# A change to a kernel

A Trainium2 kernel in Tile for eight cores. Each change is traced through the code before it is run; then its result is given, and at the end why.

## The inputs

From the reference program:

~~~python
D_MODEL = 1024
BATCH = 1
SEQ = 256
DEPTH = 1
HG_HEADS = 4
HG_DK = 128
HG_DV = 128
HG_KEY_WIDTH = HG_HEADS * HG_DK
HG_WIDTH = HG_HEADS * HG_DV
HG_CHUNK = 64
MB_HEADS = 8
MB_DH = 64
MB_WIDTH = MB_HEADS * MB_DH
MB_BLOCK = 256
MB_TOPK = 3
MB_QCHUNK = 16
REL_BUCKETS = 32
REL_MAX_DIST = 128
N_GROUPS = 4
EXPERTS_PER_GROUP = 8
N_EXPERTS = N_GROUPS * EXPERTS_PER_GROUP
TOP_K = 2
EXPERT_HIDDEN = 512
MOE_BLOCK = 128
DN_ALPHA = (2.0 * DEPTH) ** 0.25
DN_BETA = (8.0 * DEPTH) ** -0.25
NORM_EPS = 1e-5
IN_SIZES = (HG_KEY_WIDTH, HG_KEY_WIDTH, HG_WIDTH, HG_WIDTH, MB_WIDTH, MB_WIDTH, MB_WIDTH, D_MODEL, D_MODEL)
IN_COLS = sum(IN_SIZES)
kernel_name = 'hybrid_hgrn2_moba_hmoe_block'
_drawn_inputs = setup_float32
def setup_float32(seed: int = 0) -> dict:
    key = jax.random.key(0)
    ks = jax.random.split(key, 20)
    f32 = jnp.float32
    L = DEPTH
    def normal(k, shape, std):
        return jax.random.normal(k, shape, f32) * std
    col_scale = jnp.concatenate([jnp.full((n,), s, f32) for n, s in
                                 zip(IN_SIZES, (1.0, 1.0, DN_BETA, 1.0, 1.0, 1.0, DN_BETA, 1.0, 1.0))])
    return {
        'x': normal(ks[0], (BATCH, SEQ, D_MODEL), 1.0),
        'w_in': normal(ks[1], (L, D_MODEL, IN_COLS), D_MODEL ** -0.5) * col_scale,
        'b_in': normal(ks[2], (L, IN_COLS), 0.02),
        'lb_logits': normal(ks[3], (L + 1, HG_KEY_WIDTH), 0.5),
        'hg_norm_g': 1.0 + normal(ks[4], (L, HG_WIDTH), 0.1),
        'rel_bias': normal(ks[5], (REL_BUCKETS, MB_HEADS), 0.5),
        'w_proj_a': normal(ks[6], (L, HG_WIDTH, D_MODEL), DN_BETA * HG_WIDTH ** -0.5),
        'w_proj_b': normal(ks[7], (L, MB_WIDTH, D_MODEL), DN_BETA * MB_WIDTH ** -0.5),
        'w_out': normal(ks[8], (L, D_MODEL, D_MODEL), DN_BETA * D_MODEL ** -0.5),
        'ln1_g': 1.0 + normal(ks[9], (L, D_MODEL), 0.1),
        'ln1_b': normal(ks[10], (L, D_MODEL), 0.02),
        'w_group': normal(ks[11], (L, D_MODEL, N_GROUPS), D_MODEL ** -0.5),
        'b_group': normal(ks[12], (L, N_GROUPS), 0.01),
        'w_expert': normal(ks[13], (L, D_MODEL, N_EXPERTS), D_MODEL ** -0.5),
        'b_expert': normal(ks[14], (L, N_EXPERTS), 0.01),
        'w_gate_up': normal(ks[15], (L, N_EXPERTS, D_MODEL, 2 * EXPERT_HIDDEN), D_MODEL ** -0.5),
        'w_down': normal(ks[16], (L, N_EXPERTS, EXPERT_HIDDEN, D_MODEL), DN_BETA * EXPERT_HIDDEN ** -0.5),
        'ln2_g': 1.0 + normal(ks[17], (L, D_MODEL), 0.1),
        'ln2_b': normal(ks[18], (L, D_MODEL), 0.02),
    }
def setup_float32(seed=0):
    import zlib
    import numpy as np
    out = dict(_drawn_inputs(seed))
    spreads = {}
    factors = {'b_in': 4.448,
     'lb_logits': 6.653,
     'hg_norm_g': 3.82,
     'rel_bias': 4.593,
     'b_group': 15.424,
     'b_expert': 22.48,
     'ln2_b': 2.925}
    for name, (base, spread) in spreads.items():
        noise = np.random.default_rng([zlib.crc32(name.encode()), seed]).standard_normal(out[name].shape)
        drawn = base * np.exp(spread * noise) if base else spread * noise
        out[name] = __import__('jax').numpy.asarray(drawn.astype(out[name].dtype))
    for name, factor in factors.items():
        out[name] = (out[name] * factor).astype(out[name].dtype)
    return out
def setup_inputs():
    return {k: jnp.asarray(v).astype(jnp.bfloat16) for k, v in setup_float32(0).items()}
~~~

## The kernel

This version passes the check below.

~~~python
import contextlib
import math
import ml_dtypes
import numpy as np
import concourse.bass as bass
from concourse import mybir
BF = mybir.dt.bfloat16
F32 = mybir.dt.float32
ALU = mybir.AluOpType
ACTF = mybir.ActivationFunctionType
AX = mybir.AxisListType
ALPHA = 2.0 ** 0.25
EPS = 1e-5
LEVELS = (64, 32, 16, 8, 4, 2, 1)
CAP = 64
DEPTH = 4
N0, N1, N2, N3 = 6, 7, 4, 3
N4 = 48 - N0 - N1 - N2 - N3
GROUPS = [list(range(8))]
def input_shard_spec():
    A = ("core_a", "core_b", "hbm")
    return {
        "w_gate_up": (None, A, None, None),
        "w_down": (None, A, None, None),
        "w_out": (None, A, None),
        "w_proj_a": (None, None, A),
        "w_proj_b": (None, None, A),
    }
def _bucket(d):
    if d < 16:
        return d
    v = np.float32(np.log(np.float32(d) / np.float32(16))) / np.float32(math.log(128 / 16)) * np.float32(16)
    return min(16 + int(np.float32(v)), 31)
def _tables():
    cols, off = [], {}
    def put(name, arr):
        off[name] = sum(c.shape[1] for c in cols)
        cols.append(arr.reshape(128, -1).astype(np.float32))
    mk = np.zeros((32, 6, 32))
    for l, h in enumerate(LEVELS[2:]):
        for s in range(32):
            for t in range(32):
                if s // (2 * h) == t // (2 * h) and s % (2 * h) < h <= t % (2 * h):
                    mk[s, l, t] = 1
    mk[:, 5, :] = np.eye(32)
    put("mask", np.tile(mk.reshape(32, 192), (4, 1)))
    sel = np.zeros((128, 2, 2, 16))
    for r in range(128):
        for ql in range(2):
            sel[r, ql, ql, r % 16] = 1
    put("sel", sel)
    st = np.zeros((128, 128))
    for m in range(128):
        for n in range(128):
            if m // 64 == n // 64 and m % 16 == n % 16:
                st[m, n] = 1.0 / 1024
    put("seltok", st)
    oh = np.zeros((128, 384))
    for i in range(384):
        if i >= 128:
            oh[_bucket(i - 128), i] = 1
        else:
            oh[32, i] = -1e30
    put("oh", oh[:, ::-1])
    rw = np.zeros((128, 128))
    for m in range(128):
        rw[m // 16, m] = 1
    put("rows", rw)
    return np.concatenate(cols, 1).astype(ml_dtypes.bfloat16), off
def kernel(tc, ins, outs):
    nc = tc.nc
    out = outs[0]
    V, S, G, T, Q = nc.vector, nc.scalar, nc.gpsimd, nc.tensor, nc.sync
    tab, off = _tables()
    NT = tab.shape[1]
    tab_d = nc.inline_tensor(tab, name="k_tab")
    SYNC = mybir.DependencyInfo(mybir.DependencyClass.Sync, mybir.DependencyReason.DATA)
    def dep(a, b, why):
        tc.add_manual_dep(a.ins, b.ins.name, SYNC, reason=why)
    with (
        tc.tile_pool(name="w", bufs=1) as wp,
        tc.tile_pool(name="s", bufs=1) as sp,
        tc.tile_pool(name="ps", bufs=8, space=bass.MemoryType.PSUM) as pp,
        tc.tile_pool(name="dr", bufs=1, space=bass.MemoryType.DRAM) as dp,
    ):
        def sb(name, shape, dt=F32, tag=None):
            return sp.tile(shape, dt, name=name, tag=tag or name)
        def psf(name):
            return pp.tile([128, 512], F32, name=name, tag="ps")
        def psb(name):
            return pp.tile([128, 1024], BF, name=name, tag="ps")
        with contextlib.ExitStack() as ctx:
            hgA = sb("hgA", [128, 8, 128], BF)
            mbA = sb("mbA", [128, 4, 256], BF)
            p1r = sb("p1r", [128, 2, 1024], BF)
            x1n = sb("x1n", [128, 8, 256], BF)
            cA = sb("cA", [128, 2, 32])
            p2r = sb("p2r", [128, 2, 1024], BF)
            x2n = sb("x2n", [128, 8, 256], BF)
            recvs = [hgA, mbA, p1r, x1n, cA, p2r, x2n]
            ctx.enter_context(tc.manual_schedule())
            cc = ctx.enter_context(tc.collective(replica_groups=GROUPS, shared_outs=[r[:] for r in recvs], sems=10))
            se = cc.sems
            def xchg(k, dst, src, **kw):
                inc = cc.remote_dma_broadcast_einops(dst, src, remote_sem=se[k], **kw)
                cc.wait_inc(se[k], inc, acquire=[dst])
            S.preload_act_table_set("natural_log_exp_and_others")
            x = sb("x", [128, 2, 1024], BF)
            cst = sb("cst", [128, NT], BF)
            wi = wp.tile([128, 8, 960], BF, name="wi")
            bi = sb("bi", [1, 960], BF)
            ones = sb("ones", [128, 512], BF)
            xsrc = ins["x"][0].rearrange("(a p) d -> p a d", p=128)
            win = ins["w_in"][0]
            loads = []
            def paced(o, i, lag=3):
                c = Q.dma_start(out=o, in_=i)
                if len(loads) >= lag:
                    dep(c, loads[-lag], "keep the queues short")
                loads.append(c)
            def load_t(eng, name, w):
                eng.dma_start(out=cst[:, off[name] : off[name] + w], in_=tab_d[:, off[name] : off[name] + w])
            wgu = wp.tile([128, 4, 8, 1024], BF, name="wgu")
            rows = wgu[0:1, 3].rearrange("o k n -> o (k n)")
            lbr, ngr_, bir = rows[:, 0:1024], rows[:, 1024:1536], rows[:, 1536:7168]
            rbf = sb("rbf", [33, 8], BF)
            G.memset(rbf[:], 1.0)
            S.dma_start(out=x[:, 0], in_=xsrc[:, 0])
            Q.dma_start(out=lbr.rearrange("o (s n) -> o s n", s=2), in_=ins["lb_logits"][:, :].unsqueeze(0))
            S.dma_start(out=x[:, 1], in_=xsrc[:, 1])
            Q.dma_start(out=bir, in_=ins["b_in"][0:1, :])
            pq = nc.sync.partition_id()
            S.dma_start(out=rbf[0:32, :], in_=ins["rel_bias"][:, :])
            S.dma_start(out=cst[0:33, off["oh"] : off["oh"] + 512], in_=tab_d[0:33, off["oh"] : off["oh"] + 512])
            S.dma_start(out=ngr_, in_=ins["hg_norm_g"][0:1, :])
            tms = sb("tms", [128, 128])
            G.iota(tms[:], pattern=[[1, 128]], base=0, channel_multiplier=-1, allow_small_or_imprecise_dtypes=True)
            V.memset(ones[:], 1.0)
            ident = sb("ident", [128, 128], BF)
            V.tensor_scalar(ident[:], tms[:], 0.0, None, ALU.is_equal)
            ident = ident[:]
            mown = sb("mown", [128, 8, 128], BF)
            V.tensor_scalar(mown[:, 7], tms[:], 0.0, None, ALU.is_ge)
            for l, h in enumerate(LEVELS):
                c_ = mown[:, 7].rearrange("p (n w) -> p n w", w=2 * h)
                V.tensor_tensor(out=mown[:, l].rearrange("p (n w) -> p n w", w=2 * h), in0=c_, in1=c_[:, :, h - 1 : h].broadcast_to([128, 64 // h, 2 * h]), op=ALU.not_equal)
            pv = nc.vector.partition_id()
            hv = pv // 2
            mprev = sb("mprev", [128, 128], BF)
            ltri = sb("ltri", [128, 128], BF)
            V.tensor_scalar(mprev[:], tms[:], 0.0, None, ALU.is_lt)
            V.tensor_scalar(ltri[:], tms[:], 0.0, None, ALU.is_gt)
            head = pq // 2
            segs, pos = {}, 0
            for name, base, n in (
                ("i", 1024 + head * 128, 128), ("f", 512 + head * 128, 128), ("g", 1536 + head * 128, 128),
                ("q", head * 128, 128), ("v", 3072 + pq * 64, 64), ("mq", 2048 + pq * 64, 64),
                ("mk", 2560 + pq * 64, 64), ("ga", 3584 + pq * 128, 128), ("gb", 4608 + pq * 128, 128),
            ):
                segs[name] = (pos, n, base)
                pos += n
            boff = {"q": 0, "f": 128, "i": 256, "g": 384, "mq": 512, "mk": 576, "v": 640, "ga": 704, "gb": 832}
            def load_w(name):
                p0, n, base = segs[name]
                paced(wi[:, :, p0 : p0 + n], win[:, bass.ds(base, n)].rearrange("(k p) n -> p k n", p=128))
            load_w("f")
            load_w("q")
            Asb = sb("Asb", [128, 128], BF)
            G.memset(Asb[:], 0.0)
            nhalf = sb("nhalf", [128, 1])
            G.memset(nhalf[:], -0.5)
            epsr = sb("epsr", [128, 2])
            G.memset(epsr[:, 0:1], 0.0)
            G.memset(epsr[:, 1:2], EPS)
            par = sb("par", [128, 2])
            G.iota(par[:], pattern=[[1, 2]], base=0, channel_multiplier=0, allow_small_or_imprecise_dtypes=True)
            onef = sb("onef", [1, 128])
            G.memset(onef[:], 1.0)
            lnr = sb("lnr", [8, 4, 256], BF)
            for n, nm_ in enumerate(("ln1_g", "ln1_b", "ln2_g", "ln2_b")):
                ap0 = ins[nm_][0:1, :]
                G.dma_start(out=lnr[:, n, :], in_=bass.AP(ap0.tensor, ap0.offset, [[0, 2], [256, 4], [1, 256]]))
            wr = sb("wr", [128, 4, 2, 36], BF)
            wrg = sb("wrg", [128, 4, 2, 4], BF)
            wre = sb("wre", [128, 4, 2, 32], BF)
            G.dma_start(out=wrg[:].rearrange("p q h e -> p q (h e)"), in_=ins["w_group"][0].rearrange("(q p h) e -> p q (h e)", q=4, h=2))
            G.dma_start(out=wre[:].rearrange("p q h e -> p q (h e)"), in_=ins["w_expert"][0].rearrange("(q p h) e -> p q (h e)", q=4, h=2))
            br = sb("br", [1, 36], BF)
            G.dma_start(out=br[:, 0:4], in_=ins["b_group"][0:1, :])
            G.dma_start(out=br[:, 4:36], in_=ins["b_expert"][0:1, :])
            load_w("mq")
            load_w("mk")
            load_w("i")
            load_w("v")
            load_w("g")
            load_w("ga")
            load_w("gb")
            wpa = wp.tile([128, 4, 128], BF, name="wpa")
            wpb = wp.tile([128, 4, 128], BF, name="wpb")
            wo = wp.tile([128, 1024], BF, name="wo")
            paced(wpa[:], ins["w_proj_a"][0].rearrange("(h p) n -> p h n", p=128))
            paced(wpb[:], ins["w_proj_b"][0].rearrange("(p j) n -> p j n", j=4))
            paced(wo[:], ins["w_out"][0])
            wd = wp.tile([128, 4, 4, 1024], BF, name="wd")
            chunks, parts = [], []
            for e in range(4):
                gu = ins["w_gate_up"][0, e].rearrange("(k p) n -> p k n", p=128)
                dn = ins["w_down"][0, e].rearrange("(k p) n -> p k n", p=128)
                for c in range(8):
                    parts.append((wgu[:, e, c], gu[:, c]))
                for c in range(4):
                    if e < 3:
                        parts.append((wd[:, e, c], dn[:, c]))
                    else:
                        k, n_ = slice(c % 2 * 2, c % 2 * 2 + 2), slice(c // 2 * 512, c // 2 * 512 + 512)
                        parts.append((wd[:, e, k, n_], dn[:, k, n_]))
            def stream(n, after=None):
                for i in range(n):
                    o, s_ = parts[len(chunks)]
                    c = Q.dma_start(out=o, in_=s_)
                    if i == 0 and after is not None:
                        dep(c, after, "leave the queues to the exchange")
                    prev = (loads + chunks)[-DEPTH]
                    dep(c, prev, "pace the weight stream")
                    chunks.append(c)
            stream(N0)
            jf = sb("jf", [128, 1])
            def warm(n):
                pw = psf("pwm")
                for _ in range(n):
                    T.matmul(pw[:], lhsT=ones[:, 0:128], rhs=ones[:], start=True, stop=True)
            warm(4)
            xT = sb("xT", [128, 8, 256], BF)
            def x_t(a):
                for kh in range(2):
                    pt_ = psb("xtp")
                    for k in range(4):
                        kk_ = 4 * kh + k
                        T.transpose(pt_[:, k * 128 : (k + 1) * 128], x[:, a, kk_ * 128 : (kk_ + 1) * 128], ident)
                    eng = V.tensor_copy if kh == 0 else S.copy
                    eng(xT[:, 4 * kh : 4 * kh + 4, a * 128 : (a + 1) * 128], pt_[:, 0:512].rearrange("p (k t) -> p k t", k=4))
            x_t(0)
            lbd = sb("lbd1", [1, 2, 128])
            l0 = lbr[:, bass.ds(hv * 128, 128)]
            l1 = lbr[:, bass.ds(hv * 128 + 512, 128)]
            V.tensor_tensor(out=lbd[:, 0], in0=l1, in1=l0, op=ALU.subtract)
            V.tensor_tensor(out=lbd[:, 1], in0=l0, in1=l1, op=ALU.subtract)
            V.tensor_scalar(lbd[:], lbd[:], 40.0, None, ALU.min)
            rbt = sb("rbt", [33, 1], BF)
            V.tensor_copy(rbt[:], rbf[:, bass.ds(pv, 1)])
            x_t(1)
            xO = sb("xO", [128, 8, 128], BF)
            V.tensor_copy(xO[:], xT[:, :, bass.ds((pv % 2) * 128, 128)])
            for b0, r0, n_, w_, d_ in ((0, 0, 4, 128, hv * 128), (512, 2048, 3, 64, pv * 64), (704, 3584, 2, 128, pv * 128)):
                src_ = bir[:, r0 : r0 + n_ * (512 if r0 < 3584 else 1024)].rearrange("o (s n) -> o s n", s=n_)
                V.tensor_copy(bi[0:1, b0 : b0 + n_ * w_].rearrange("o (s n) -> o s n", s=n_), src_[:, :, bass.ds(d_, w_)])
            V.tensor_copy(jf[:], par[:, bass.ds(pv % 2, 1)])
            ngr = sb("ngr", [1, 128], BF)
            V.tensor_copy(ngr[:], ngr_[:, bass.ds(hv * 128, 128)])
            def proj_tok(o, lhs, name):
                p0, n, _ = segs[name]
                for k in range(8):
                    T.matmul(o, lhsT=lhs[:, k], rhs=wi[:, k, p0 : p0 + n], start=(k == 0), stop=False)
                T.matmul(o, lhsT=ones[0:1, 0:128], rhs=bi[0:1, boff[name] : boff[name] + n], start=False, stop=True)
            def proj_col(o, rhs, name, ntok):
                p0, n, _ = segs[name]
                for k in range(8):
                    T.matmul(o, lhsT=wi[:, k, p0 : p0 + n], rhs=rhs[:, k], start=(k == 0), stop=False)
                T.matmul(o, lhsT=bi[0:1, boff[name] : boff[name] + n], rhs=ones[0:1, 0:ntok], start=False, stop=True)
            x0 = xT[:, :, 0:128]
            x1_ = xT[:, :, 128:256]
            def b2(ap, n):
                return ap.unsqueeze(1).broadcast_to([ap.shape[0], n, ap.shape[1]])
            def fl(ap):
                return ap.rearrange("p a b -> p (a b)")
            BIGE = float(2.0**62)
            S.activation(lbd[:], lbd[:], ACTF.Exp)
            S.activation(lbd[:], lbd[:], ACTF.Ln, bias=1.0)
            S.activation(lbd[:], lbd[:], ACTF.Exp, scale=-1.0)
            warm(1)
            pf = psf("pf")
            proj_tok(pf[:, 128:256], x0, "f")
            proj_tok(pf[:, 0:128], xO, "f")
            ef = sb("ef", [128, 2, 128])
            S.activation(fl(ef[:]), pf[:, 0:256], ACTF.Exp, scale=-1.0)
            V.tensor_scalar(ef[:], ef[:], BIGE, None, ALU.min)
            plb = psf("plb")
            T.matmul(plb[:, 0:256], lhsT=onef[:], rhs=fl(lbd[:]), start=True, stop=True)
            lb_ = plb[:, 0:128]
            oml = sb("oml", [128, 128])
            S.copy(oml[:], plb[:, 128:256])
            ohp = psf("ohp")
            o_ = off["oh"]
            T.matmul(ohp[:, 0:384], lhsT=rbt[:].broadcast_to([33, 128]), rhs=cst[0:33, o_ : o_ + 384], start=True, stop=True)
            png = psf("png")
            T.matmul(png[:, 0:128], lhsT=ones[0:1, 0:128], rhs=ngr[:], start=True, stop=True)
            L1 = sb("L1", [128, 2, 128])
            L2 = sb("L2", [128, 2, 128])
            tl = sb("tl", [128, 2, 128])
            V.tensor_tensor(out=tl[:], in0=ef[:], in1=b2(lb_, 2), op=ALU.mult)
            S.activation(L1[:], ef[:], ACTF.Ln, bias=1.0)
            S.activation(L2[:], tl[:], ACTF.Ln, bias=1.0)
            wrow = sb("wrow", [128, 384], BF)
            V.tensor_copy(wrow[:], ohp[:, 0:384])
            load_t(G, "mask", 192 + 64 + 128)
            tb = sb("tb", [128, 256], BF)
            w0 = wrow[0:1, :]
            G.dma_start(out=tb[:], in_=bass.AP(w0.tensor, w0.offset + 127, [[384, 1], [-1, 128], [1, 256]]))
            pqt = psf("pqt")
            proj_col(pqt[:, 0:128], xO, "q", 128)
            lf = sb("lf", [128, 2, 128])
            lhi = sb("lhi", [128, 2, 128], BF)
            llo = sb("llo", [128, 2, 128], BF)
            V.tensor_tensor(out=lf[:], in0=L2[:], in1=L1[:], op=ALU.subtract)
            V.tensor_copy(lhi[:], lf[:])
            V.tensor_tensor(out=llo[:], in0=lf[:], in1=lhi[:], op=ALU.subtract)
            rf = sb("rf", [128, 2, 128])
            S.activation(rf[:], L1[:], ACTF.Exp, scale=-1.0)
            G.tensor_tensor(out=ef[:], in0=ef[:], in1=b2(oml[:], 2), op=ALU.mult)
            xs = sb("xs", [128, 256], BF)
            xr4 = ins["x"][0].rearrange("(a s p) (q f) -> s a q p f", a=2, s=8, q=4)
            pg_ = nc.gpsimd.partition_id()
            for a in range(2):
                G.dma_start(out=xs[64 * a : 64 * a + 64, :], in_=xr4[bass.ds(pg_, 1), a][0])
            seltok = sb("seltok", [128, 128])
            G.tensor_copy(seltok[:], cst[:, off["seltok"] : off["seltok"] + 128])
            G.tensor_copy(wr[:, :, :, 0:4], wrg[:])
            G.tensor_copy(wr[:, :, :, 4:36], wre[:])
            iota = sb("iota", [128, CAP])
            G.iota(iota[:], pattern=[[1, CAP]], base=-1000, channel_multiplier=0, allow_small_or_imprecise_dtypes=True)
            eq = sb("eq", [128, 128])
            S.activation(eq[:], pqt[:, 0:128], ACTF.Exp, scale=-1.0)
            V.tensor_scalar(eq[:], eq[:], BIGE, None, ALU.min)
            S.activation(eq[:], eq[:], ACTF.Ln, bias=1.0)
            S.activation(eq[:], eq[:], ACTF.Exp, scale=-1.0)
            kb = sb("kb", [128, 2, 128], BF)
            V.tensor_tensor(out=kb[:], in0=ef[:], in1=rf[:], op=ALU.mult)
            qT = sb("qT", [128, 128], BF)
            V.tensor_tensor(out=qT[:], in0=pqt[:, 0:128], in1=eq[:], op=ALU.mult)
            pm = psf("pm")
            proj_col(pm[0:64, 0:256], xT, "mq", 256)
            E = sb("E", [128, 9, 128], BF)
            QE = sb("QE", [128, 8, 128], BF)
            KE = sb("KE", [128, 7, 128], BF)
            for hlf in (1, 0):
                pe = psf("pe")
                for src, st in ((lhi, True), (llo, False)):
                    T.matmul(pe[:], lhsT=src[:, 0], rhs=fl(mown[:, 4 * hlf : 4 * hlf + 4]), start=st, stop=not st)
                S.activation(fl(E[:, 4 * hlf : 4 * hlf + 4]), pe[:], ACTF.Exp)
                if hlf:
                    pk = psb("pk")
                    for a in range(2):
                        T.transpose(pk[:, a * 128 : (a + 1) * 128], kb[:, a], ident)
                    kT = sb("kT", [128, 2, 128], BF)
                    V.tensor_copy(fl(kT[:]), pk[:, 0:256])
            pe = psf("pe")
            for src, st in ((lhi, True), (llo, False)):
                T.matmul(pe[:, 0:128], lhsT=src[:, 1], rhs=mprev[:], start=st, stop=not st)
            S.activation(E[:, 8], pe[:, 0:128], ACTF.Exp)
            proj_col(pm[0:64, 256:512], xT, "mk", 256)
            V.tensor_tensor(out=QE[:, 4:8], in0=E[:, 4:8], in1=b2(qT[:], 4), op=ALU.mult)
            V.tensor_tensor(out=KE[:, 4:7], in0=E[:, 4:7], in1=b2(kT[:, 0], 3), op=ALU.mult)
            V.tensor_tensor(out=QE[:, 0:4], in0=E[:, 0:4], in1=b2(qT[:], 4), op=ALU.mult)
            V.tensor_tensor(out=KE[:, 0:4], in0=E[:, 0:4], in1=b2(kT[:, 0], 4), op=ALU.mult)
            KP = sb("KP", [128, 128], BF)
            V.tensor_tensor(out=KP[:], in0=E[:, 8], in1=kT[:, 1], op=ALU.mult)
            mq = sb("mq", [64, 256], BF)
            mk = sb("mk", [64, 256], BF)
            S.mul(mq[:], pm[0:64, 0:256], 0.125)
            S.copy(mk[:], pm[0:64, 256:512])
            pS = psf("pS")
            for b in range(4):
                sl = slice(32 * b, 32 * b + 32)
                for l in range(6):
                    kl = KE[:, 2 + l, sl] if l < 5 else kT[:, 0, sl]
                    ql = QE[:, 2 + l, sl] if l < 5 else qT[:, sl]
                    T.matmul(pS[sl, l * 32 : l * 32 + 32], lhsT=kl, rhs=ql, start=True, stop=True, tile_position=(0, 32 * b))
            pA = psf("pA")
            T.matmul(pA[:, 0:128], lhsT=KP[:], rhs=QE[:, 7], start=True, stop=True)
            T.matmul(pA[0:64, 192:256], lhsT=KE[:, 0, 0:64], rhs=QE[:, 0, 64:128], start=True, stop=True)
            T.matmul(pA[0:32, 160:192], lhsT=KE[:, 1, 0:32], rhs=QE[:, 1, 32:64], start=True, stop=True)
            T.matmul(pA[64:96, 224:256], lhsT=KE[:, 1, 64:96], rhs=QE[:, 1, 96:128], start=True, stop=True)
            pz = psf("pz")
            T.matmul(pz[:, 0:128], lhsT=mq[:, 0:128], rhs=mk[:, 0:128], start=True, stop=False)
            T.matmul(pz[:, 0:128], lhsT=ident, rhs=tb[:, 128:256], start=False, stop=True)
            T.matmul(pz[:, 128:384], lhsT=mq[:, 128:256], rhs=mk[:], start=True, stop=False)
            T.matmul(pz[:, 128:384], lhsT=ident, rhs=tb[:], start=False, stop=True)
            pi = psf("pi")
            proj_tok(pi[:, 0:128], xO, "i")
            proj_tok(pi[:, 128:256], x0, "i")
            Sm = sb("Sm", [128, 6, 32])
            V.tensor_tensor(out=fl(Sm[:]), in0=pS[:, 0:192], in1=cst[:, off["mask"] : off["mask"] + 192], op=ALU.mult)
            AsT = sb("AsT", [128, 32], BF)
            with nc.allow_low_precision("one nonzero term per sum"):
                V.tensor_reduce(out=AsT[:], in_=Sm[:].rearrange("p a b -> p b a"), axis=AX.X, op=ALU.add)
            nm = sb("nm", [128, 2])
            V.tensor_reduce(out=nm[:, 0:1], in_=pz[:, 0:128], axis=AX.X, op=ALU.max, negate=True)
            V.tensor_reduce(out=nm[:, 1:2], in_=pz[:, 128:384], axis=AX.X, op=ALU.max, negate=True)
            APv = sb("APv", [128, 128], BF)
            S.mul(APv[:], pA[:, 0:128], jf[:])
            S.copy(Asb[0:64, 64:128], pA[0:64, 192:256])
            S.copy(Asb[0:32, 32:64], pA[0:32, 160:192])
            S.copy(Asb[64:96, 96:128], pA[64:96, 224:256])
            for b in range(4):
                sl = slice(32 * b, 32 * b + 32)
                S.copy(Asb[sl, sl], AsT[sl])
            pb = sb("pb", [128, 384], BF)
            rsum = sb("rsum", [128, 2])
            S.activation(pb[:, 0:128], pz[:, 0:128], ACTF.Exp, bias=nm[:, 0:1], accum_out=rsum[:, 0:1])
            S.activation(pb[:, 128:384], pz[:, 128:384], ACTF.Exp, bias=nm[:, 1:2], accum_out=rsum[:, 1:2])
            rr = sb("rr", [128, 2])
            V.reciprocal(rr[:], rsum[:])
            V.tensor_scalar(pb[:, 0:128], pb[:, 0:128], rr[:, 0:1], None, ALU.mult)
            V.tensor_scalar(pb[:, 128:384], pb[:, 128:384], rr[:, 1:2], None, ALU.mult)
            rs_ = sb("rs_", [128, 1])
            vi = sb("vi", [128, 2, 128], BF)
            S.copy(fl(vi[:]), pi[:, 0:256])
            pv_ = psf("pv")
            proj_tok(pv_[:, 0:64], x0, "v")
            proj_tok(pv_[:, 64:128], x1_, "v")
            pg = psf("pg")
            proj_tok(pg[:, 0:128], xO, "g")
            eg = sb("eg", [128, 128])
            S.activation(eg[:], pg[:, 0:128], ACTF.Exp, scale=-1.0)
            po = psf("po")
            T.matmul(po[:, 0:128], lhsT=APv[:], rhs=vi[:, 1], start=True, stop=False)
            T.matmul(po[:, 0:128], lhsT=Asb[:], rhs=vi[:, 0], start=False, stop=True)
            junk = sb("junk", [128, 128])
            ss = sb("ss", [128, 1])
            S.activation(junk[:], po[:, 0:128], ACTF.Square, accum_out=ss[:])
            V.tensor_scalar(eg[:], eg[:], BIGE, None, ALU.min)
            S.activation(eg[:], eg[:], ACTF.Ln, bias=1.0)
            S.activation(eg[:], eg[:], ACTF.Exp, scale=-1.0)
            V.tensor_scalar(ss[:], ss[:], 128 * EPS, None, ALU.add)
            G.tensor_tensor(out=rs_[:], in0=ss[:], in1=nhalf[:], op=ALU.pow)
            mv = sb("mv", [128, 2, 64], BF)
            V.tensor_copy(mv[:].rearrange("t a (j p) -> t a j p", j=4), pv_[:, 0:128].rearrange("t (a p j) -> t a j p", a=2, j=4))
            gg = sb("gg", [128, 128])
            V.tensor_tensor(out=gg[:], in0=pg[:, 0:128], in1=eg[:], op=ALU.mult)
            V.scalar_tensor_tensor(out=gg[:], in0=gg[:], scalar=128**0.5, in1=png[:, 0:128], op0=ALU.mult, op1=ALU.mult)
            on = sb("on", [128, 128], BF)
            V.scalar_tensor_tensor(out=on[:], in0=po[:, 0:128], scalar=rs_[:], in1=gg[:], op0=ALU.mult, op1=ALU.mult)
            def tanh_half(o, i):
                S.activation(o, i, ACTF.Tanh, scale=0.5)
            sg = []
            def gate(nmg):
                pgt = psf("pgt")
                proj_col(pgt[:, 0:256], xT, nmg, 256)
                t = sb("sg_" + nmg, [128, 256])
                tanh_half(t[:], pgt[:, 0:256])
                sg.append(t)
            gate("ga")
            ppt = psb("ppt")
            for c in range(3):
                T.transpose(ppt[:, c * 128 : (c + 1) * 128], pb[:, c * 128 : (c + 1) * 128], ident)
            pT = sb("pT", [128, 384], BF)
            V.tensor_copy(pT[:], ppt[:, 0:384])
            pmo = psf("pmo")
            T.matmul(pmo[0:64, 0:128], lhsT=mv[:, 0], rhs=pT[:, 0:128], start=True, stop=True)
            T.matmul(pmo[0:64, 128:256], lhsT=mv[:, 0], rhs=pT[:, 128:256], start=True, stop=False)
            T.matmul(pmo[0:64, 128:256], lhsT=mv[:, 1], rhs=pT[:, 256:384], start=False, stop=True)
            mo_ = sb("mo_", [64, 256], BF)
            mo_i = V.tensor_copy(mo_[:], pmo[0:64, 0:256])
            pot = psb("pot")
            T.transpose(pot[:, 0:128], on[:], ident)
            hg = sb("hg", [128, 128], BF)
            hg_i = V.tensor_copy(hg[:], pot[:, 0:128])
            gate("gb")
            p1 = sb("p1", [128, 2, 1024], BF, "p12")
            x1b = sb("x1b", [128, 256], BF)
            cw = sb("cw", [32, 32])
            x2b = sb("x2b", [128, 256], BF)
            lnp = sb("lnp", [128, 4, 256], BF)
            xa = sb("xa", [128, 256], F32, "tl")
            xah = sb("xah", [128, 256], BF)
            xal = sb("xal", [128, 256], BF)
            def layer_norm(n, src, hi, lo):
                ps, pst = psf("pl"), psf("pst")
                sq, sm_, mv_ = (sb("ln%d%s" % (n, c), [128, w]) for c, w in (("q", 1), ("s", 1), ("m", 4)))
                jk, jd = sb("ln%dj" % n, [128, 256], F32, "lnjk"), sb("ln%dd" % n, [128, 256], F32, "lnjd")
                v = ps[:, 0:256]
                T.matmul(v, lhsT=ident, rhs=hi, start=True, stop=False, skip_group_check=True)
                T.matmul(v, lhsT=ident, rhs=lo, start=False, stop=False, skip_group_check=True)
                for qh in range(2):
                    for a in range(2):
                        for ql in range(2):
                            c0 = (2 * qh + ql) * 256
                            b0 = 64 * a + 32 * qh
                            T.matmul(ps[b0 : b0 + 32, 0:256], lhsT=cst[:, off["sel"] + 32 * ql : off["sel"] + 32 * ql + 32],
                                     rhs=src[:, a, c0 : c0 + 256], start=False, stop=(ql == 1), tile_position=(0, b0), skip_group_check=True)
                S.activation(jk[:], v, ACTF.Square, accum_out=sq[:])
                V.tensor_scalar(jd[:], v, 1.0, 0.0, ALU.mult, ALU.add, accum_out=sm_[:])
                T.matmul(pst[:, 1:2], lhsT=seltok[:], rhs=sq[:], start=True, stop=True)
                T.matmul(pst[:, 0:1], lhsT=seltok[:], rhs=sm_[:], start=True, stop=True)
                V.tensor_tensor(out=mv_[:, 0:2], in0=pst[:, 0:2], in1=epsr[:], op=ALU.add)
                V.scalar_tensor_tensor(out=mv_[:, 2:3], in0=mv_[:, 0:1], scalar=mv_[:, 0:1], in1=mv_[:, 1:2], op0=ALU.mult, op1=ALU.subtract, reverse1=True)
                G.tensor_tensor(out=mv_[:, 3:4], in0=mv_[:, 2:3], in1=nhalf[:], op=ALU.pow)
                V.scalar_tensor_tensor(out=jd[:], in0=v, scalar=mv_[:, 0:1], in1=lnp[:, n], op0=ALU.subtract, op1=ALU.mult)
                return jd[:], mv_[:, 3:4]
            xchg(1, mbA[:], mo_[:], repeat="R (j p) f -> S (R p) j f", sizes={"p": 16})
            xchg(0, hgA[:], hg[:], repeat="R p f -> S p R f")
            G.tensor_scalar(xa[:], xs[:], ALPHA, None, ALU.mult)
            G.tensor_copy(xah[:], xa[:])
            G.tensor_tensor(out=xal[:], in0=xa[:], in1=xah[:], op=ALU.subtract)
            stream(N1, mo_i)
            pya = psf("pya")
            for h in range(4):
                T.matmul(pya[:, 0:256], lhsT=wpa[:, h], rhs=hgA[:, 2 * h : 2 * h + 2].rearrange("p a b -> p (a b)"), start=(h == 0), stop=(h == 3))
            pyb = psf("pyb")
            for h in range(4):
                T.matmul(pyb[:, 0:256], lhsT=wpb[:, h], rhs=mbA[:, h], start=(h == 0), stop=(h == 3))
            u1 = sb("u1", [128, 256], F32, "lf")
            u2 = sb("u2", [128, 256])
            ub = sb("ub", [128, 256], BF)
            for a in range(2):
                c = slice(128 * a, 128 * a + 128)
                V.scalar_tensor_tensor(out=u1[:, c], in0=sg[0][:, c], scalar=1.0, in1=pya[:, c], op0=ALU.add, op1=ALU.mult)
                V.scalar_tensor_tensor(out=u2[:, c], in0=sg[1][:, c], scalar=1.0, in1=pyb[:, c], op0=ALU.add, op1=ALU.mult)
                V.tensor_tensor(out=ub[:, c], in0=u1[:, c], in1=u2[:, c], op=ALU.add)
            for h in range(2):
                plr = psf("plr")
                T.matmul(plr[:], lhsT=cst[0:8, off["rows"] : off["rows"] + 128], rhs=lnr[:, 2 * h : 2 * h + 2].rearrange("p a b -> p (a b)"), start=True, stop=True)
                V.tensor_copy(lnp[:, 2 * h : 2 * h + 2].rearrange("p a b -> p (a b)"), plr[:])
            for hf in range(2):
                for a in range(2):
                    po2 = psf("po2")
                    T.matmul(po2[:], lhsT=ub[:, a * 128 : (a + 1) * 128], rhs=wo[:, hf * 512 : hf * 512 + 512], start=True, stop=True)
                    o_p1 = p1[:, a, hf * 512 : hf * 512 + 512]
                    if a == 0:
                        S.mul(o_p1, po2[:], 0.5)
                    else:
                        p1_i = V.tensor_scalar(o_p1, po2[:], 0.5, None, ALU.mult)
                h = slice(hf * 512, hf * 512 + 512)
                xchg((2, 3)[hf], p1r[:, :, h], p1[:, :, h], rearrange="R (S p) a f -> S (R p) a f")
            stream(N2, p1_i)
            t1, r1 = layer_norm(0, p1r, xah[:], xal[:])
            x1_i = V.scalar_tensor_tensor(out=x1b[:], in0=t1, scalar=r1, in1=lnp[:, 1], op0=ALU.mult, op1=ALU.add)
            xchg(4, x1n[:], x1b[:], repeat="R (b p) f -> S (R p) b f", sizes={"p": 16})
            stream(N3, x1_i)
            x1f = sb("x1f", [128, 256], F32, "ef")
            V.scalar_tensor_tensor(out=x1f[:], in0=t1, scalar=r1, in1=lnp[:, 1], op0=ALU.mult, op1=ALU.add)
            px = psb("px")
            for hf in range(2):
                T.transpose(px[:, hf * 128 : hf * 128 + 128], x1b[:].rearrange("p (t h) -> p h t", h=2)[:, hf], ident)
            xt1 = sb("xt1", [128, 4, 2, 2, 16], BF)
            S.copy(xt1[:], px[:, 0:256].rearrange("p (h a q t) -> p q h a t", h=2, a=2, q=4))
            plg = psf("plg")
            for q in range(4):
                for hf in range(2):
                    T.matmul(plg[0:32, 0:36], lhsT=xt1[:, q, hf].rearrange("p a t -> p (a t)"), rhs=wr[:, q, hf], start=(q == 0 and hf == 0), stop=False)
            T.matmul(plg[0:32, 0:36], lhsT=ones[0:1, 0:32], rhs=br[:], start=False, stop=True)
            lg = plg[0:32, 0:36]
            warm(8)
            rt = sb("rt", [32, 8])
            V.tensor_reduce(out=rt[:, 1:2], in_=lg[:, 0:4], axis=AX.X, op=ALU.max, negate=True)
            ge = sb("ge", [32, 4])
            S.activation(ge[:], lg[:, 0:4], ACTF.Exp, bias=rt[:, 1:2], accum_out=rt[:, 2:3])
            gm = sb("gm", [32, 4])
            V.tensor_scalar(gm[:], lg[:, 0:4], rt[:, 1:2], 0.0, ALU.add, ALU.is_lt)
            em = sb("em", [32, 4, 8])
            V.scalar_tensor_tensor(out=em[:], in0=gm[:].unsqueeze(2).broadcast_to([32, 4, 8]), scalar=-1e30, in1=lg[:, 4:36].rearrange("p (g e) -> p g e", g=4), op0=ALU.mult, op1=ALU.add)
            m8 = sb("m8", [32, 8])
            emf = em[:].rearrange("p g e -> p (g e)")
            V.max(out=m8[:], in_=emf)
            V.tensor_scalar(rt[:, 3:4], m8[:, 0:1], -1.0, None, ALU.mult)
            ee = sb("ee", [32, 32])
            S.activation(ee[:], emf, ACTF.Exp, bias=rt[:, 3:4])
            nu = sb("nu", [32, 32])
            V.scalar_tensor_tensor(out=nu[:], in0=emf, scalar=m8[:, 1:2], in1=ee[:], op0=ALU.is_ge, op1=ALU.mult, accum_out=rt[:, 4:5])
            V.tensor_tensor(out=rt[:, 5:6], in0=rt[:, 4:5], in1=rt[:, 2:3], op=ALU.mult)
            V.reciprocal(rt[:, 6:7], rt[:, 5:6])
            cw_i = V.tensor_scalar(cw[:], nu[:], rt[:, 6:7], None, ALU.mult)
            xchg(5, cA[:], cw[:], repeat="R (a p) e -> S (R p) a e", sizes={"p": 16})
            xc = sb("xc", [128, 256], F32, "rf")
            G.tensor_scalar(xc[:], x1f[:], ALPHA, None, ALU.mult)
            xch = sb("xch", [128, 256], BF)
            xcl = sb("xcl", [128, 256], BF)
            G.tensor_copy(xch[:], xc[:])
            G.tensor_tensor(out=xcl[:], in0=xc[:], in1=xch[:], op=ALU.subtract)
            stream(N4, cw_i)
            S.preload_act_table_set("silu_and_others")
            cm = sb("cm", [128, 2, 4])
            V.tensor_copy(cm[:], cA[:, :, bass.ds(pv * 4, 4)])
            slb = sb("slb", [128, 8], BF)
            cmf = cm[:].rearrange("p a e -> p (a e)")
            V.tensor_scalar(slb[:], cmf, 0.0, None, ALU.is_gt)
            pp_ = psf("pp_")
            lt = ltri[:]
            T.matmul(pp_[:, 0:4], lhsT=lt, rhs=slb[:, 0:4], start=True, stop=True)
            T.matmul(pp_[:, 4:8], lhsT=lt, rhs=slb[:, 4:8], start=True, stop=False)
            T.matmul(pp_[:, 4:8], lhsT=ones[:, 0:128], rhs=slb[:, 0:4], start=False, stop=True)
            pos_ = sb("pos_", [128, 8])
            V.scalar_tensor_tensor(out=pos_[:], in0=slb[:], scalar=-1000.0, in1=pp_[:, 0:8], op0=ALU.mult, op1=ALU.add)
            P = sb("P", [128, 8, CAP], BF)
            V.tensor_tensor(out=P[:], in0=iota[:].unsqueeze(1).broadcast_to([128, 8, CAP]), in1=pos_[:].unsqueeze(2).broadcast_to([128, 8, CAP]), op=ALU.is_equal)
            PW = sb("PW", [128, 8, CAP], BF, "E")
            G.tensor_tensor(out=PW[:], in0=P[:], in1=cmf.unsqueeze(2).broadcast_to([128, 8, CAP]), op=ALU.mult)
            xg = sb("xg", [128, 8, 4 * CAP], BF, "xT")
            x1v = x1n[:].rearrange("p b f -> p (b f)")
            for d2 in range(4):
                pgx = psf("pgx")
                for d in (2 * d2, 2 * d2 + 1):
                    for a in range(2):
                        T.matmul(pgx[:, (d % 2) * 256 : (d % 2) * 256 + 256], lhsT=x1v[:, a * 1024 + d * 128 : a * 1024 + d * 128 + 128],
                                 rhs=P[:, 4 * a : 4 * a + 4].rearrange("p e c -> p (e c)"), start=(a == 0), stop=(a == 1))
                eng = S.copy if d2 % 2 else V.tensor_copy
                eng(xg[:, 2 * d2 : 2 * d2 + 2].rearrange("p a b -> p (a b)"), pgx[:])
            ppw = psb("ppw")
            for sh in range(2):
                for a in range(2):
                    T.transpose(ppw[:, (2 * sh + a) * 128 : (2 * sh + a + 1) * 128], PW[:, 4 * a + 2 * sh : 4 * a + 2 * sh + 2].rearrange("p e c -> p (e c)"), ident)
            pwT = sb("pwT", [128, 4, 128], BF, "KE")
            V.tensor_copy(pwT[:].rearrange("p a b -> p (a b)"), ppw[:, 0:512])
            p2 = sb("p2", [128, 2, 1024], BF, "p12")
            ysb = sb("ysb", [128, 2, 1024], BF, "x")
            ht = sb("ht", [128, 4, 4, CAP], BF, "QE")
            def gate_up(e, fill=0):
                pgu = psf("pgu")
                for k in range(8):
                    for m in range(8):
                        T.matmul(pgu[:, m * 64 : m * 64 + 64], lhsT=wgu[:, e, k, m * 128 : m * 128 + 128], rhs=xg[:, k, e * 64 : e * 64 + 64], start=(k == 0 and m == 0), stop=(k == 7), skip_group_check=True)
                    if fill and k >= 4:
                        warm(fill)
                sl = sb("sl%d" % e, [128, 256], F32, ("lbd", "lbB", "L1", "L2")[e])
                S.activation(sl[:], pgu[:, 0:256], ACTF.Silu)
                V.tensor_tensor(out=ht[:, e].rearrange("p a b -> p (a b)"), in0=pgu[:, 256:512], in1=sl[:], op=ALU.mult)
            def down(py, e, hf):
                b0 = 64 * (e % 2)
                for kt in range(4):
                    T.matmul(py[b0 : b0 + 64, :], lhsT=ht[:, e, kt], rhs=wd[:, e, kt, hf * 512 : hf * 512 + 512], start=(kt == 0), stop=(kt == 3), tile_position=(0, b0))
            def ycopy(py, sh, hf):
                eng = S.copy if hf == 0 else V.tensor_copy
                eng(ysb[:, sh, hf * 512 : hf * 512 + 512], py[:])
            gate_up(0)
            gate_up(1)
            for hf in range(2):
                py = psf("py")
                down(py, 0, hf)
                down(py, 1, hf)
                ycopy(py, 0, hf)
            gate_up(2)
            pcs = [psf("pc") for _ in range(4)]
            for i in range(4):
                T.matmul(pcs[i][:], lhsT=pwT[:, i // 2], rhs=ysb[:, 0, i % 2 * 512 : i % 2 * 512 + 512], start=True, stop=False)
            pys = [psf("py") for _ in range(2)]
            for hf in range(2):
                down(pys[hf], 2, hf)
            gate_up(3, 1)
            warm(3)
            for hf in range(2):
                h = slice(hf * 512, hf * 512 + 512)
                down(pys[hf], 3, hf)
                S.copy(ysb[:, 1, hf * 512 : hf * 512 + 256], pys[hf][:, 0:256])
                V.tensor_copy(ysb[:, 1, hf * 512 + 256 : hf * 512 + 512], pys[hf][:, 256:512])
                for a in range(2):
                    T.matmul(pcs[2 * a + hf][:], lhsT=pwT[:, 2 + a], rhs=ysb[:, 1, h], start=False, stop=True)
                    eng = S.copy if a == 0 else V.tensor_copy
                    eng(p2[:, a, h], pcs[2 * a + hf][:])
                xchg((6, 7)[hf], p2r[:, :, h], p2[:, :, h], rearrange="R (S p) a f -> S (R p) a f")
            t2, r2 = layer_norm(2, p2r, xch[:], xcl[:])
            for a in range(2):
                h = slice(64 * a, 64 * a + 64)
                V.scalar_tensor_tensor(out=x2b[h], in0=t2[h], scalar=r2[h], in1=lnp[h, 3], op0=ALU.mult, op1=ALU.add)
                xchg((8, 9)[a], x2n[:, 4 * a : 4 * a + 4], x2b[h], repeat="R (b p) f -> S (R p) b f", sizes={"p": 16})
        for a in range(2):
            (Q, S)[a].dma_start(out=out[0, a * 128 : (a + 1) * 128, :], in_=x2n[:, 4 * a : 4 * a + 4].rearrange("p q f -> p (q f)"))
~~~

## The check

Each version is built for the chip and then run in the instruction-level simulator with its race detector on. The run must end, and the outputs must be finite and agree with the reference within bounds. A version can fail by a data race, a semaphore race, a deadlock, NaN or inf, wrong values, a read of memory that it has not written, or a refusal by the build. The simulator fills memory that was never written with NaN and refuses most reads of bytes that still belong to an earlier tile. Tile gives a tile its slot at its first write; tiles of one tag take their slots in the order in which the code first writes them, while other ready work may be reordered; a deadlock over slots is found when the kernel is built. The race detector takes semaphore waits and drains, with what follows from them, as order. Queue order serves between TensorE's matmuls and transposes, except in the row-tile case below; on another engine it does not order a compute instruction's write after an earlier compute instruction's read, whatever the distance. It also counts as data races, when nothing orders them, two engines on one PSUM bank and 32-partition quadrant, reads included; two matmuls from different row tiles of one tiling mode into one bank and quadrant; and two Pool instructions in which different Q7 cores both read or both write the same 16 partitions, the cores being counted from each operand's start partition. A wait on an engine's compute instruction covers its earlier compute instructions. Most reads of SBUF or PSUM bytes last written under another tensor's name are refused, padding included.

## Change 1, to the kernel above

~~~diff
--- before.py
+++ after.py
@@ -327,7 +327,7 @@
             G.tensor_copy(wr[:, :, :, 0:4], wrg[:])
             G.tensor_copy(wr[:, :, :, 4:36], wre[:])
             iota = sb("iota", [128, CAP])
-            G.iota(iota[:], pattern=[[1, CAP]], base=-1000, channel_multiplier=0, allow_small_or_imprecise_dtypes=True)
+            G.iota(iota[:], pattern=[[1, CAP]], base=-1040, channel_multiplier=0, allow_small_or_imprecise_dtypes=True)
             eq = sb("eq", [128, 128])
             S.activation(eq[:], pqt[:, 0:128], ACTF.Exp, scale=-1.0)
             V.tensor_scalar(eq[:], eq[:], BIGE, None, ALU.min)
@@ -589,10 +589,15 @@
             T.matmul(pp_[:, 0:4], lhsT=lt, rhs=slb[:, 0:4], start=True, stop=True)
             T.matmul(pp_[:, 4:8], lhsT=lt, rhs=slb[:, 4:8], start=True, stop=False)
             T.matmul(pp_[:, 4:8], lhsT=ones[:, 0:128], rhs=slb[:, 0:4], start=False, stop=True)
+            pcn = psf("pcn")
+            for a in range(2):
+                T.matmul(pcn[:, 0:4], lhsT=ones[:, 0:128], rhs=slb[:, 4 * a : 4 * a + 4], start=(a == 0), stop=(a == 1))
             pos_ = sb("pos_", [128, 8])
             V.scalar_tensor_tensor(out=pos_[:], in0=slb[:], scalar=-1000.0, in1=pp_[:, 0:8], op0=ALU.mult, op1=ALU.add)
             P = sb("P", [128, 8, CAP], BF)
             V.tensor_tensor(out=P[:], in0=iota[:].unsqueeze(1).broadcast_to([128, 8, CAP]), in1=pos_[:].unsqueeze(2).broadcast_to([128, 8, CAP]), op=ALU.is_equal)
+            most = sb("most", [128, 1], mybir.dt.int32)
+            V.tensor_reduce(out=most[:], in_=pcn[:, 0:4], axis=AX.X, op=ALU.max)
             PW = sb("PW", [128, 8, CAP], BF, "E")
             G.tensor_tensor(out=PW[:], in0=P[:], in1=cmf.unsqueeze(2).broadcast_to([128, 8, CAP]), op=ALU.mult)
             xg = sb("xg", [128, 8, 4 * CAP], BF, "xT")
@@ -631,6 +636,41 @@
             def ycopy(py, sh, hf):
                 eng = S.copy if hf == 0 else V.tensor_copy
                 eng(ysb[:, sh, hf * 512 : hf * 512 + 512], py[:])
+            def more(e, pos2, fa, fb):
+                wi2 = wp.tile([128, 7680], BF, name="wi2", tag="wi")
+                xg2, ht2 = wi2[:, 0:512], wi2[:, 512:768]
+                P2, PW2 = (wi2[:, c : c + 128].rearrange("p (a c) -> p a c", a=2) for c in (768, 896))
+                h2, ysb2 = wi2[0:64, 1024:1536], wi2[0:64, 1536:2560]
+                pwT2 = wi2[0:64, 2560:2816]
+                sl2 = sb("more_s", [64, 512], F32, "x")
+                pe_ = sb("more_p", [128, 2, 2], F32, "lbd")
+                V.tensor_copy(pe_[:, 0], pos2[:].rearrange("p (a e) -> p e a", a=2)[:, bass.ds(e, 1)])
+                V.tensor_copy(pe_[:, 1], cm[:].rearrange("p a e -> p e a")[:, bass.ds(e, 1)])
+                V.tensor_tensor(out=P2, in0=iota[:].unsqueeze(1).broadcast_to([128, 2, CAP]), in1=pe_[:, 0].unsqueeze(2).broadcast_to([128, 2, CAP]), op=ALU.is_equal)
+                V.tensor_tensor(out=PW2, in0=P2, in1=pe_[:, 1].unsqueeze(2).broadcast_to([128, 2, CAP]), op=ALU.mult)
+                for a in range(2):
+                    T.matmul(fb[0:64, a * 128 : a * 128 + 128], lhsT=PW2[:, a], rhs=ident, start=True, stop=True)
+                V.tensor_copy(pwT2, fb[0:64, 0:256])
+                for d in range(8):
+                    for a in range(2):
+                        T.matmul(fa[:, d * 64 : d * 64 + 64], lhsT=x1v[:, a * 1024 + d * 128 : a * 1024 + d * 128 + 128], rhs=P2[:, a], start=(a == 0), stop=(a == 1))
+                V.tensor_copy(xg2, fa[:])
+                gu = wgu[:].rearrange("p e k n -> p e (k n)")
+                dn = wd[:].rearrange("p e k n -> p e (k n)")
+                for o, c in ((fa, 0), (fb, 512)):
+                    for k in range(8):
+                        T.matmul(o[0:64, :], lhsT=xg2[:, k * 64 : k * 64 + 64], rhs=gu[:, bass.ds(e, 1), k * 1024 + c : k * 1024 + c + 512][:, 0], start=(k == 0), stop=(k == 7))
+                S.activation(sl2[:], fa[0:64, :], ACTF.Silu)
+                V.tensor_tensor(out=h2, in0=fb[0:64, :], in1=sl2[:], op=ALU.mult)
+                for k in range(4):
+                    T.matmul(fa[:, k * 64 : k * 64 + 64], lhsT=h2[:, k * 128 : k * 128 + 128], rhs=ident[0:64, 0:64], start=True, stop=True)
+                V.tensor_copy(ht2, fa[:, 0:256])
+                for hf, o in enumerate((fa, fb)):
+                    for k in range(4):
+                        T.matmul(o[0:64, :], lhsT=ht2[:, k * 64 : k * 64 + 64], rhs=dn[:, bass.ds(e, 1), k * 1024 + hf * 512 : k * 1024 + hf * 512 + 512][:, 0], start=(k == 0), stop=(k == 3))
+                    V.tensor_copy(ysb2[:, hf * 512 : hf * 512 + 512], o[0:64, :])
+                for i in range(4):
+                    T.matmul(pcs[i][:], lhsT=pwT2[:, i // 2 * 128 : i // 2 * 128 + 128], rhs=ysb2[:, i % 2 * 512 : i % 2 * 512 + 512], start=False, stop=False)
             gate_up(0)
             gate_up(1)
             for hf in range(2):
@@ -645,6 +685,15 @@
             pys = [psf("py") for _ in range(2)]
             for hf in range(2):
                 down(pys[hf], 2, hf)
+            n_most = nc.values_load(most[0:1, 0:1], min_val=0, max_val=256)
+            with tc.If(n_most > 24):
+                fa, fb = psf("fa"), psf("fb")
+                pos2 = sb("pos2", [128, 8])
+                V.tensor_copy(pos2[:], pos_[:])
+                with tc.For_i(24, n_most, CAP):
+                    V.tensor_scalar(pos2[:], pos2[:], -float(CAP), None, ALU.add)
+                    with tc.For_i(0, 4) as e:
+                        more(e, pos2, fa, fb)
             gate_up(3, 1)
             warm(3)
             for hf in range(2):
~~~

### Trace

1. The diff by hunk.
   - `iota` base goes from -1000 to -1040 (SBUF `iota`, [128, 64] F32).
   - A new PSUM tile `pcn` (tag "ps") gets two accumulating matmuls into columns 0:4, and a new int32 SBUF tile `most` takes the max of `pcn[:, 0:4]`.
   - A new function `more` uses `wi2` (pool `wp`, tag "wi"), `more_s` (pool `sp`, tag "x"), `more_p` (pool `sp`, tag "lbd"), PSUM tiles `fa` and `fb`, and adds into `pcs`.
   - Before `gate_up(3, 1)`: `nc.values_load` of `most`, `tc.If(n_most > 24)`, tiles `fa`, `fb` (tag "ps"), `pos2` (own tag), a `For_i(24, n_most, CAP)` and a `For_i(0, 4)` that calls `more`.

2. Does the shifted base lose tokens? A routed token of rank r has `pos_` = r - 1000. The iota holds -1040 to -977, so the slot is c = r + 40. Rank 0 goes to slot 40, rank 23 to slot 63, rank 24 to none. The main pass now serves 24 tokens per expert. An unrouted token has `pos_` between 0 and 256 and matches nothing. In the loop's first trip `pos2` = r - 1064, so c = r - 24: ranks 24 to 87. The second trip takes ranks 88 to 151. The last possible trip starts at 216 and takes 216 to 279. With `pos2` lowered by at most 4 × 64 = 256, unrouted values stay at -256 or above, far from -977. The ranges join without a gap, and `n_most > 24` is the matching threshold.

3. Is `pcn` right? `ones` is [128, 128], `slb[:, 0:4]` starts the group, `slb[:, 4:8]` stops it. Every partition gets the count per expert over 256 tokens. The Trainium skill says a group's first matmul clears the bank's bits and later ones add; `start=(a == 0)` does so. `most` is a VectorE reduction with a single PSUM input and SBUF output, at most 256, exact in fp32 before the conversion. `most[0:1, 0:1]` is written before the load reads it.

4. PSUM slots: eight. At the `If`, `pcs` holds four and the second `pys` pair holds two. The `pgu` of `gate_up(2)` has been read by its Silu and its multiply, so it can go. `fb` is written first in `more` and `fa` next, which makes eight. After the block, `gate_up(3, 1)` needs one for `pgu` and one for `pwm`, the places `fa` and `fb` leave. Nothing in `more` needs a ninth bank, so the "ps" tag closes.

5. Tag "wi": `wi2` is [128, 7680] bf16, 15360 bytes per partition, the same as `wi` at 8 × 960 × 2. The last reader of `wi` is `proj_col` in `gate("gb")`, long before. The highest column used is 2815. Each region of `wi2` read in `more` is written earlier in the same trip: `P2` before the gather, `PW2` before its transposing matmul, `xg2` before gate-up, `h2` before its transposition, `ht2` before down, `pwT2` and `ysb2` before the `pcs` matmuls. No unwritten read there.

6. Tag "lbd": `pe_` is 16 bytes per partition. The other tile of that tag is `sl0` from `gate_up(0)`, whose last reader is the multiply into `ht[:, 0]`. The early `lbd` variable has the tag "lbd1", so it does not share. This tag closes.

7. Tag "x": `sl2 = sb("more_s", [64, 512], F32, "x")`. `sb` calls `sp.tile` and the pool is `tc.tile_pool(name="s", bufs=1)`, so tag "x" has one slot. Its tiles in order of first write are `x`, then `ysb = sb("ysb", [128, 2, 1024], BF, "x")`, then `sl2`. The size, 2048 bytes, fits in 4096. Is `ysb` finished when `sl2` is first written?
   - `ycopy(py, 0, hf)` writes `ysb[:, 0]` before `gate_up(2)`, so `ysb` takes the slot there.
   - The `pcs` matmuls with `ysb[:, 0, ...]` read it before the `If`.
   - After the `If`, `S.copy(ysb[:, 1, hf * 512 : hf * 512 + 256], pys[hf][:, 0:256])` and its VectorE partner write it, and `rhs=ysb[:, 1, h]` reads it.
   
   So `ysb` has accessors on both sides of the block, and its release waits for the last of them.

8. Can the two sides be reordered so that the later `ysb` work comes first? `sl2` is first written by `S.activation(sl2[:], fa[0:64, :], ACTF.Silu)` inside the block. The late accessors include the `pcs` matmuls with `stop=True`, which write the same `pcs` banks that `more` accumulates into with `start=False, stop=False`; they must follow the block. The `pgu` of `gate_up(3, 1)` also needs a bank that `fa` or `fb` holds, since step 4 counts eight live. Thus the block needs `sl2`, `sl2` needs the release of `ysb`, that release needs the `stop=True` matmuls, and those need the block. This is a closed cycle.

9. Could the condition avoid it at run time? The slot is assigned when the kernel is built, where the body of the `If` is scheduled whatever `n_most` holds. The cycle does not depend on the routing counts.

10. Remaining places, briefly.
    - Operands of `more`: `fa` and `fb` take fp32 matmul output of at most 512 columns; K is 128 or 64 with both operands starting at partition 0. VectorE reads no more than one PSUM tensor per instruction (`fb` and `sl2` in the multiply).
    - `pwT2` is [64, 256] and each half is used as lhsT against `ysb2` on 64 partitions, giving 128 × 512: legal.
    - The restarted groups in `fa` follow each other and each is complete before the next clears bits; the `pcs` groups sit in other banks, so their sums keep their bits.
    - `wgu` and `wd` of all four experts are read inside the block; the `stream(N4, cw_i)` loads were issued earlier, so the reads only wait.

11. Weighing. Rank arithmetic, PSUM count and tags "wi" and "lbd" hold. The single slot of tag "x" is asked for by `more_s` while `ysb` still has writes and reads to come, and those cannot precede the block. That is certain on every schedule and is met at build, before any simulated access. The forecast is a slot deadlock found when the kernel is built.

Verdict before the run: it deadlocks (chance of passing: 4 in 100).

### Result

The version deadlocked.

~~~text
concourse.bass_interp.DeadlockException: Deadlock detected!
Tile more_s_1070 (needed by I-1039, BassTileConditionalBlock from kernel.py::689) is waiting for a slot of tag 'x' of pool 's' (bufs=1); all of that tag's slots are held by ysb_781.
If the tiles on a line above must be live at the same time, raise bufs= for their tag or give some of them another tag.
Core 0, ins I-1134, InstMatmult from kernel.py::626 deadlocked waiting for instruction I-1079, InstMatmult from kernel.py::656 to start in instruction I-1134
Core 0, ins I-1134, InstMatmult from kernel.py::626 deadlocked waiting for instruction I-1039, BassTileConditionalBlock from kernel.py::689 to start in instruction I-1134
Core 0, ins I-1135, InstMatmult from kernel.py::626 deadlocked waiting for instruction I-1079, InstMatmult from kernel.py::656 to start in instruction I-1135
Core 0, ins I-1135, InstMatmult from kernel.py::626 deadlocked waiting for instruction I-1134, InstMatmult from kernel.py::626 to start in instruction I-1135
Core 0, ins I-1136, InstMatmult from kernel.py::626 deadlocked waiting for instruction I-1135, InstMatmult from kernel.py::626 to start in instruction I-1136
Core 0, ins I-1137, InstMatmult from kernel.py::626 deadlocked waiting for instruction I-1136, InstMatmult from /op
~~~

## Trying a fix

Steps 7 and 8 found this: more_s_1070 is needed by block I-1039 while ysb_781 holds the one slot of tag 'x', and I-1134 to I-1136 wait behind the block. `sl2` needs 2048 bytes in a slot already dead: tag "E", whose `PW` ends at the `ppw` transposes.

~~~diff
--- before.py
+++ after.py
@@ -643,5 +643,5 @@
                 h2, ysb2 = wi2[0:64, 1024:1536], wi2[0:64, 1536:2560]
                 pwT2 = wi2[0:64, 2560:2816]
-                sl2 = sb("more_s", [64, 512], F32, "x")
+                sl2 = sb("more_s", [64, 512], F32, "E")
                 pe_ = sb("more_p", [128, 2, 2], F32, "lbd")
                 V.tensor_copy(pe_[:, 0], pos2[:].rearrange("p (a e) -> p e a", a=2)[:, bass.ds(e, 1)])
~~~

Tag "E" is 2304 bytes, from `E` at 9 × 128 × 2, so `sl2` adds no space. `PW` is read only by the `ppw` transposes, all ahead of the block and none dependent on it, so the cycle opens. Eight PSUM banks still suffice. The remaining risk is what the deadlock hid: the first simulated run of the nested loops, the unit dimension in the copies into `pe_`, and accumulation into `pcs` from inside a conditional block. Chance of passing: 77 in 100.

The patched version passed the check.

The run confirms that tag "E" frees the block: the build orders it, the simulated run passes, and `more_p` may stay on "lbd". It does not show how many loop trips ran, since no routing counts are printed, and the patched version was not run on a chip. The patch cures the fault and gives up no part of the change; the code shows no other place to mend.

## Why change 1 failed

The deciding rule is that a slot is held until every accessor of its tile is done. It comes from the message and Tile's release rule. Before the change, tag "x" went only from `x` to `ysb`: `x` was last read by the transposes in `x_t`, long before `ycopy(py, 0, hf)` first wrote `ysb`, and no third tile asked for the slot.

On a chip. The build stops while the instructions are being ordered, so no program exists and nothing reaches a chip.

The trace in hindsight. The forecast was right. Steps 7 and 8 decided it, and both hold: `ysb` has accessors on both sides of the block, and the `pcs` banks keep its later reads behind it. The message names no tile that waits for a slot of tag "ps", so the bank that step 8 adds for `gate_up(3, 1)` is not what it reports; the order of first writes already holds that matmul behind the block. The deadlock came at build, as step 9 expected, before `n_most` had a value. One detail of step 3 is wrong without changing its result: the tile `ones` is [128, 512], and the matmuls read its [128, 128] slice `ones[:, 0:128]`. The pass of the patched version, which keeps the "wi", "lbd", PSUM and rank code, agrees with steps 2, 4, 5 and 6.

To carry over. When inserted code borrows a tag, check that one of the tag's slots can come free for it: the tile that holds the slot must have no read or write that has to wait for the inserted code. With bufs=1 there is only one such tile, and a conditional block is scheduled as one unit, so everything that waits for any part of it counts.
